# A change to a kernel

A Trainium2 kernel in raw Bass. Each change is traced through the code before it is run; then its result is given, and at the end why.

## The inputs

From the reference program:

~~~python
D_MODEL = 1024
BATCH = 1
SEQ = 512
DEPTH = 2
GRID_W = 64
CTX_LEN = 256
HEAD_DIM = 64
N_Q_HEADS = 8
N_KV_HEADS = 2
GQA_GROUP = N_Q_HEADS // N_KV_HEADS
ATTN_WIDTH = N_Q_HEADS * HEAD_DIM
KV_WIDTH = N_KV_HEADS * HEAD_DIM
CONV_GROUPS = 4
CONV_WIDTH = CONV_GROUPS * 64
CONV_K = 3
FOURIER_GROUPS = 4
FOURIER_GROUP_DIM = 64
FOURIER_WIDTH = FOURIER_GROUPS * FOURIER_GROUP_DIM
N_BRANCHES = 3
D_FF = 4 * D_MODEL
Q_BLOCK = 128
ROPE_THETA = 10000.0
ROPE_HALF = HEAD_DIM // 2
EPS = 1e-6
N_MOD = 6
OFF_B = 0
OFF_C = OFF_B + CONV_WIDTH
OFF_X = OFF_C + CONV_WIDTH
OFF_F = OFF_X + CONV_WIDTH
OFF_Q = OFF_F + FOURIER_WIDTH
OFF_K = OFF_Q + ATTN_WIDTH
OFF_V = OFF_K + KV_WIDTH
OFF_G = OFF_V + KV_WIDTH
IN_WIDTH = OFF_G + N_BRANCHES * D_MODEL
N_EVEN = (DEPTH + 1) // 2
N_ODD = DEPTH // 2
CONF_WIDTH = D_MODEL // 2
CONF_KERNEL = 31
LRU_WIDTH = D_MODEL // 2
LRU_HEADS = 8
LRU_HEAD_DIM = LRU_WIDTH // LRU_HEADS
LRU_CONV = 4
LRU_C = 8.0
AB_OUT = CONF_WIDTH + LRU_WIDTH
def setup_inputs(seed=0):
    out = dict(first_inputs(seed))
    for name, value in second_inputs(seed + 1).items():
        if name != "x":
            out[name + "_2"] = value
    return out
def setup_inputs(seed=0):
    import zlib
    import numpy as np
    out = dict(_drawn_inputs(seed))
    spreads = {}
    factors = {'ctx': 2.874,
     'g_q': 8.0,
     'g_k': 8.0,
     'conf_ln_b_2': 3.896,
     'lru_b_a_2': 22.341,
     'lru_b_x_2': 8.0}
    for name, (base, spread) in spreads.items():
        noise = np.random.default_rng([zlib.crc32(name.encode()), seed]).standard_normal(out[name].shape)
        drawn = base * np.exp(spread * noise) if base else spread * noise
        out[name] = __import__('jax').numpy.asarray(drawn.astype(out[name].dtype))
    for name, factor in factors.items():
        out[name] = (out[name] * factor).astype(out[name].dtype)
    return out
~~~

## The kernel

This version passes the check below. Parts that the changes do not touch are left out, as marked.

~~~python
from contextlib import ExitStack
import numpy as np
import concourse.bass as bass
from concourse import mybir
F32 = mybir.dt.float32
F32R = mybir.dt.float32r
ALU = mybir.AluOpType
ACT = mybir.ActivationFunctionType
AX_X = mybir.AxisListType.X
P = 128
D = 1024
KB = D // P
SEQ = 512
CTX = 256
DEPTH = 2
HEAD = 64
N_HEADS = 8
# ... lines 18 to 20 left out
EPS = 1e-6
R = 4
TILE = KB * P
# ... lines 24 to 48 left out
    cols, at = {}, 0
# ... lines 50 to 59 left out
        cols[name] = (at, n)
        at += n
    return cols, at
VCOL, N_VCOL = vector_columns()
def plan():
    steps, at = [], 0
    def add(kind, n, layer=0, stream="main"):
        nonlocal at
        steps.append((kind, layer, stream, at))
        at += n + 4 * MOD_GROUPS.get((kind, layer, stream), (0, 0, 0))[2]
# ... lines 70 to 93 left out
    add("pre_ffn", 0, 0)
# ... lines 95 to 104 stand in the diff
    add("ffn", FFN_TILES, 1)
    add("post_ffn", 0, 1)
    return steps, at
def stream_tiles(w):
    out = []
    def cols(m, first, n):
        part = m[:, first:first + n * P].reshape(KB, P, n, P)
        out.extend(part.transpose(2, 1, 0, 3).reshape(n, P, TILE))
# ... lines 113 to 129 left out
    def fill(layer, stream):
        w_in, of = w["w_in"][layer], HALF_GROUPS[layer, stream][0]
        for kind, i in fill_tiles(layer, stream):
# ... lines 133 to 142 left out
        for first, n in FFN_GROUPS:
# ... lines 144 to 151 left out
    for kind, layer, stream, at in plan()[0]:
        assert at == len(out), (kind, at, len(out))
        if (kind, layer, stream) in MOD_GROUPS:
# ... lines 155 to 196 left out
        elif kind == "mix_out":
            cols(w["ml_w_out_2"][0] if layer else w["ab_w_out_2"][0], 0, 8)
        elif kind == "ffn":
# ... lines 200 to 217 stand in the diff
    def put(name, v):
        at, n = VCOL[name]
# ... lines 220 to 268 left out
        self.n, self.i, self.per, self.at = {}, None, {}, {}
    def now(self, sem, more=0):
        n = self.n.get(id(sem), 0) + more
        if self.i is not None and id(sem) in self.per:
            return self.i * self.per[id(sem)] + n
        assert self.i is None or n - more == self.at.get(id(sem), 0), "a count that changes in a loop"
        return n
    def next(self, sem, n=1):
        self.n[id(sem)] = self.n.get(id(sem), 0) + n
        return self.now(sem)
    def enter(self, i, per):
        self.at = dict(self.n)
# ... lines 281 to 287 left out
def build(nc, ws, vecs, mats, ropes, x_in, ctx_in, bv_in, out, upto=None):
    steps, n_tiles = plan()
    if upto is not None:
        n_tiles = steps[upto][3]
        steps = steps[:upto]
    with ExitStack() as stack:
        def sb(name, shape, dt=F32):
            return stack.enter_context(nc.sbuf_tensor(name, shape, dt))
        def sem(name):
            return stack.enter_context(nc.semaphore(name))
# ... lines 298 to 302 left out
        h_hi = sb("h_hi", [P, KB, SEQ], F32R)
        h_lo = sb("h_lo", [P, KB, SEQ], F32R)
        y_hi = sb("y_hi", [P, KB, SEQ], F32R)
        y_lo = sb("y_lo", [P, KB, SEQ], F32R)
        z = sb("z", [P, 16, SEQ])
        kv = sb("kv", [P, 12, SEQ], F32R)
        scr = sb("scr", [P, 4, SEQ])
        vec = sb("vec", [P, N_VCOL])
# ... lines 311 to 316 left out
        mx = sb("mx", [P, 2, 4])
        small = sb("small", [P, 64])
# ... lines 319 to 324 stand in the diff
        causal = mat[:, 4 * P:5 * P]
        kvf = kv[:, :, :].rearrange("p a b -> p (a b)")
# ... lines 327 to 330 left out
        v_lo = kvf[:, 6 * nk:8 * nk].rearrange("p (k g d) -> p k g d", k=KT_ALL, g=2)
# ... lines 332 to 338 stand in the diff
            return vec[:, VCOL[name][0] + i:VCOL[name][0] + i + 1]
# ... lines 340 to 344 left out
        s_bv = sem("v_bias_loaded")
        w_hi_ready = sem("w_hi_ready")
        w_ready = sem("w_ready")
        tile_done = sem("tile_done")
        post = sem("post")
# ... lines 350 to 353 left out
        t_ready = sem("t_ready")
        hi_ready = sem("hi_ready")
        lo_ready = sem("lo_ready")
# ... lines 357 to 363 left out
        s_q = sem("q_ready")
        s_st = sem("scores_t_ready")
        s_exp = sem("exp_ready")
        s_p = sem("p_ready")
        s_pv = sem("pv_done")
        s_on = sem("o_read")
# ... lines 370 to 374 left out
        s_qn = sem("q_normed")
# ... lines 376 to 379 left out
        s_gate_read = sem("fill_read_by_scalar")
        s_fill_read = sem("fill_read_by_vector")
        s_part = sem("branch_part_done")
        s_turned = sem("v_turned")
# ... lines 384 to 387 left out
        s_act = sem("activated")
# ... lines 389 to 394 stand in the diff
        s_qk_hi = sem("qk_upper_ready")
        s_prod = sem("weights_ready")
        s_prod_hi = sem("weights_upper_ready")
        s_den = sem("denominator_ready")
        s_den_sq = sem("denominator_squared")
        s_total = sem("head_total_ready")
# ... lines 401 to 437 left out
        class Fill:
            def __init__(self, layer, stream, first, shares):
# ... lines 440 to 454 left out
                    if due is not None and (kind == "gate" or t == len(self.tiles) - 1):
# ... lines 456 to 463 left out
                total = sum(cost[kind] for kind, _ in self.tiles)
# ... lines 465 to 486 left out
        def rows_read(fl, half):
            t = fl.tiles.index(("mod", 2 * half))
            return fl.reader[fl.job[t]][1]
# ... lines 490 to 495 stand in the diff
            return small[:, 24 + 8 * (n % 3):24 + 8 * (n % 3) + w]
        turn = [None]
        def grouped(eng, n, first, body, C, per=None, size=R):
            turns = n // size
            turn[0] = None
            if first + turns * size + LEAD > n_tiles:
                turns -= 1
            if turns > 1:
                with eng.Fori(0, turns, 1) as i:
                    C.enter(i, per or {})
                    turn[0] = i
                    for u in range(size):
                        body(first + u, u, i * size)
                    C.leave(turns)
                turn[0] = None
            else:
                turns = 0
            for u in range(turns * size, n):
                body(first + u, u, 0)
        def at(ap, block, off):
            if isinstance(off, int):
                return ap[:, block, :]
            return ap[:, bass.ds(off + block, 1), :].rearrange("p o n -> p (o n)")
        @block.sync
        def _(sp):
            sp.dma_start(vec[:, :], vecs).then_inc(s_vec, 16)
            sp.dma_start(raw[:, 0, :], ws[0]).then_inc(loaded[0], 16)
            sp.dma_start(mat[:, :], mats).then_inc(s_mat, 16)
            for t in range(1, R):
# ... lines 525 to 530 stand in the diff
                    sp.wait_ge(w_ready, i * R + (u + 1))
                    sp.dma_start(raw[:, u, :], ws[bass.ds(i * R + (R + u), 1)].rearrange("o p n -> (o p) n"))\
                        .then_inc(loaded[u], 16)
            for t in range((groups + 1) * R, n_tiles):
                sp.wait_ge(w_ready, t - R + 1)
                sp.dma_start(raw[:, t % R, :], ws[t]).then_inc(loaded[t % R], 16)
            sp.wait_ge(s_final, 1)
            sp.dma_start(out.rearrange("(k p) t -> p k t", p=P), x[:, :, :]).then_inc(s_out, 16)
            sp.wait_ge(s_out, 16)
        @block.scalar
        def _(act):
            C = Counts()
            def split(c, off=0):
                t = c + LEAD
                if isinstance(off, int) and t >= n_tiles:
                    return
                act.wait_ge(loaded[t % R], off * (16 // R) + 16 * (t // R + 1))
                act.wait_ge(tile_done, off + (t + 1))
                nc.scalar.activation(w_hi[:, t % R, :], raw[:, t % R, :], ACT.Copy).then_inc(w_hi_ready, 1)
            def done(c, off=0):
                act.wait_ge(tile_done, off + (c + 1 + R))
# ... lines 552 to 586 left out
            def biased(c, off, o, func, column):
                nc.scalar.activation(o, ring[:, c % R, :], func, bias=column).then_inc(evac, 1)
            def col(name, i, off):
                at0 = VCOL[name][0] + i
                return vec[:, at0:at0 + 1] if isinstance(off, int) else vec[:, bass.ds(off + at0, 1)]
# ... lines 592 to 609 left out
            def lru(first):
# ... lines 611 to 630 left out
                for b in range(4):
                    act.wait_ge(s_act, 5 + b)
                    nc.scalar.activation(z[:, 8 + b, :], z[:, 8 + b, :], ACT.Exp, scale=decay[:, b:b + 1])\
                        .then_inc(s_act, 1)
                for b in range(4):
                    act.wait_ge(t_ready, C.next(t_ready))
                    nc.scalar.activation(scr[:, b, :], scr[:, b, :], ACT.Sqrt).then_inc(s_act, 1)
            def mix_out(first):
                def body(c, u, off):
                    split(c, off)
                    done(c, off)
                    nc.scalar.activation(at(z, u, off), ring[:, c % R, :], ACT.Copy).then_inc(evac, 1)
                grouped(act, KB, first, body, C)
            def ffn(first):
                def body(c, u, off):
# ... lines 646 to 649 left out
                    done(c, off)
# ... lines 651 to 668 stand in the diff
                biased(first, 0, scr[:, 0, :], ACT.Identity, v("ml_bg"))
# ... lines 670 to 673 left out
                nc.scalar.activation(scr[f_rows, 1, :], scr[f_rows, 1, :], ACT.Ln, bias=mat[f_rows, 0:1])\
                    .then_inc(s_act, 1)
            def own_wait():
                act.wait_ge(s_row, C.next(s_row))
# ... lines 678 to 692 stand in the diff
                    q, k = z[s, h // 2, :], z[s, 4 + h // 2, :]
                    for o, src, scale in ((kv[s, b, :], q, 1.0), (kv[other, b, :], q, 1.0),
                                          (kv[s, b + 2, :], k, HEAD ** -0.5), (kv[0:HEAD, b + 3, :], k, HEAD ** -0.5)):
                        nc.scalar.activation(o, src, ACT.Copy, scale=scale).then_inc(s_qk_hi, 1)
                def exponentials(h, n):
                    act.wait_ge(s_diag, C.next(s_diag))
                    j = n * P
# ... lines 700 to 706 stand in the diff
                    k = C.now(s_prod) - prod0 - 1
                    if k >= 2:
# ... lines 709 to 730 stand in the diff
                exponentials(0, 1)
# ... lines 732 to 738 stand in the diff
                        if n < 2:
                            exponentials(h, n + 2)
                        elif h + 1 < N_HEADS:
# ... lines 742 to 757 stand in the diff
                T, src, s = length(stream), x_of(stream), int(stream == "ctx")
# ... lines 759 to 784 left out
            def v_upper(stream):
                T = length(stream)
                act.wait_ge(s_turned, C.next(s_turned))
                kt = 0 if stream == "main" else SEQ // P
                nc.scalar.activation(v_hi[:, kt:kt + T // P, :, 0:HEAD].rearrange("p k g d -> p (k g) d"),
                                     bank[3][:, :T].rearrange("p (k d) -> p k d", d=HEAD),
                                     ACT.Copy).then_inc(hi_ready, 1)
# ... lines 792 to 986 left out
            for n, (kind, layer, stream, first) in enumerate(steps):
# ... lines 988 to 1023 left out
                    ffn(first)
                elif kind == "ml_qk":
# ... lines 1026 to 1035 stand in the diff
        def _(pe):
            C = Counts()
            def three(o, a_hi, a_lo, b_hi, b_lo, start, stop):
                nc.tensor.matmul(o, a_hi, b_hi, start=start, stop=False)
                nc.tensor.matmul(o, a_hi, b_lo, start=False, stop=False)
                return nc.tensor.matmul(o, a_lo, b_hi, start=False, stop=stop)
            def ready(c, off=0):
                pe.wait_ge(w_ready, off + (c + 1))
                pe.wait_ge(post, off + (c + 1))
            def w(c, k, n=P):
                return w_hi[:, c % R, k * n:(k + 1) * n], w_lo[:, c % R, k * n:(k + 1) * n]
# ... lines 1047 to 1110 left out
            def v_turned(stream, at_post):
                T = length(stream)
                pe.wait_ge(post, at_post)
                for tt in range(T // P):
                    s = slice(tt * P, (tt + 1) * P)
                    m = nc.tensor.matmul(bank[3][:, s], z[:, 13, s], ident, start=True, stop=True)
                m.then_inc(s_turned, 1)
# ... lines 1118 to 1403 left out
            def plain(n, first, a_hi, a_lo, split_first=KB):
                k0 = C.now(lo_ready)
                C.next(lo_ready, split_first)
                def body(c, u, off):
                    ready(c, off)
                    product(c, SEQ, a_hi, a_lo, before=blocks_ready(k0) if u == 0 and split_first else None)
                grouped(pe, n, first, body, C)
            def lru(first):
# ... lines 1412 to 1428 left out
                pe.sem_inc(tile_done, 1)
            def ffn(first):
                k0 = C.now(lo_ready)
                C.next(lo_ready, KB)
                def body(c, u, off):
# ... lines 1434 to 1438 left out
                    def hidden(k):
                        if pos == 2 * n and k >= n - 2:
# ... lines 1441 to 1465 stand in the diff
                                         ident[0:8, 0:8], start=True, stop=True)
                m.then_inc(s_col, 1)
                pe.wait_ge(s_col, C.next(s_col, 2))
# ... lines 1469 to 1481 stand in the diff
                        pe.wait_ge(s_qk_hi, 4 * (h + 1))
                        pe.wait_ge(s_q, C.next(s_q, 2))
                    k = C.next(s_st) - st0 - 1
                    if k >= 2:
# ... lines 1486 to 1544 stand in the diff
            pe.wait_ge(consts, 2)
            for kind, layer, stream, first in steps:
# ... lines 1547 to 1549 left out
                elif kind == "roots":
                    pe.wait_ge(root_ready, C.now(root_ready))
# ... lines 1552 to 1574 left out
                elif kind == "mix_out":
# ... lines 1576 to 1588 stand in the diff
                    ff(stream, first)
        @block.vector
        def _(dve):
            C = Counts()
            def step(ins, sem=dve_own):
                ins.then_inc(sem, 1)
                dve.wait_ge(sem, C.next(sem))
            def issue(ins, sem=dve_own):
                ins.then_inc(sem, 1)
                return C.next(sem)
            def posted():
                dve.sem_inc(post, 1)
                C.next(post)
            def done(c, off=0):
                dve.wait_ge(tile_done, off + (c + 1 + R))
            def f(ap):
                return ap.bitcast(F32)
            def lower_w(c, off=0):
                t = c + LEAD
                if isinstance(off, int) and t >= n_tiles:
                    return
                u = t % R
                dve.wait_ge(w_hi_ready, off + (t + 1))
                nc.vector.tensor_tensor(w_lo[:, u, :], raw[:, u, :], f(w_hi[:, u, :]), ALU.subtract).then_inc(w_ready, 1)
# ... lines 1613 to 1694 left out
            def v_lower(stream):
                T = length(stream)
                kt = 0 if stream == "main" else SEQ // P
                dve.wait_ge(hi_ready, C.next(hi_ready))
                step(nc.vector.tensor_tensor(v_lo[:, kt:kt + T // P, :, 0:HEAD].rearrange("p k g d -> p (k g) d"),
                                             bank[3][:, :T].rearrange("p (k d) -> p k d", d=HEAD),
                                             f(v_hi[:, kt:kt + T // P, :, 0:HEAD].rearrange("p k g d -> p (k g) d")),
                                             ALU.subtract), lo_ready)
# ... lines 1703 to 1998 left out
            def passed(n, first):
                def body(c, u, off):
                    lower_w(c, off)
                    dve.wait_ge(evac, C.next(evac))
                    posted()
                grouped(dve, n, first, body, C, {evac: R, post: R})
            def conformer(first):
# ... lines 2006 to 2018 left out
                for pair_ in ((0, 1), (2, 3)):
                    written = {}
                    for back in range(width):
                        for b in pair_:
# ... lines 2023 to 2025 left out
                            else:
                                dve.wait_ge(dve_own, written[b])
                                ins = nc.vector.scalar_tensor_tensor(o[:, back:], z[:, b, 0:SEQ - back], w_col,
# ... lines 2029 to 2034 left out
            def lru(first):
                lower_w(first)
                for pair_ in ((0, 1), (2, 3)):
                    written = {}
                    for back in range(4):
                        for b in pair_:
# ... lines 2041 to 2043 left out
                            else:
                                dve.wait_ge(dve_own, written[b])
                                ins = nc.vector.scalar_tensor_tensor(o[:, back:], z[:, 8 + b, 0:SEQ - back], w_col,
# ... lines 2047 to 2130 left out
            def ml_gates(first):
# ... lines 2132 to 2134 left out
                dve.sem_inc(s_row, 1)
                dve.wait_ge(s_act, C.next(s_act))
# ... lines 2137 to 2141 left out
                step(nc.vector.tensor_tensor(xv[0:8, 3, :], g, run, ALU.subtract))
                step(nc.vector.tensor_tensor_scan(scr[0:8, 2, :], scr[0:8, 3, :], xv[0:8, 3, :], 0.0, ALU.add, ALU.max))
# ... lines 2144 to 2164 stand in the diff
                    dve.wait_ge(s_qk_hi, C.next(s_qk_hi, 4))
                    issue(nc.vector.tensor_tensor(kv[0:HEAD, b + 1, :], z[s, h // 2, :], f(kv[s, b, :]), ALU.subtract), s_q)
                    issue(nc.vector.scalar_tensor_tensor(kv[other, b + 2, :], z[s, 4 + h // 2, :], HEAD ** -0.5,
# ... lines 2168 to 2174 stand in the diff
                    issue(nc.vector.tensor_tensor(scr[:, n % 2, j], xv[:, h % 2, j], causal, ALU.add), s_diag)
                def weights(h, n):
                    dve.wait_ge(s_exp, C.next(s_exp, 2 if n < 3 else 1))
                    dve.wait_ge(s_st, C.next(s_st))
                    k = 4 * h + n
                    if k >= 2:
                        dve.wait_ge(s_p, p0 + k - 1)
# ... lines 2182 to 2184 left out
                def lower_part(h, n):
                    dve.wait_ge(s_prod_hi, C.next(s_prod_hi))
# ... lines 2187 to 2201 stand in the diff
                weights(0, 0)
                for k in range(4 * N_HEADS):
                    h, n = divmod(k, 4)
# ... lines 2205 to 2232 stand in the diff
            step(nc.vector.memset(eps[:, :], EPS), consts)
# ... lines 2234 to 2257 left out
            step(nc.vector.scalar_tensor_tensor(a_, a_, 2.0, r_, ALU.mult, ALU.mult))
# ... lines 2259 to 2264 stand in the diff
                    lower_w(first)
# ... lines 2266 to 2306 left out
                elif kind == "mix_out":
# ... lines 2308 to 2322 stand in the diff
def arrays_of(inputs):
    w = {k: np.asarray(a) for k, a in inputs.items()}
# ... lines 2325 to 2340 left out
~~~

## The check

Each version is built for the chip and then run in the instruction-level simulator with its race detector on. The run must end, and the outputs must be finite and agree with the reference within bounds. A version can fail by a data race, a semaphore race, a deadlock, NaN or inf, wrong values, a read of memory that it has not written, or a refusal by the build. The simulator fills memory that was never written with NaN and refuses most reads of bytes that still belong to an earlier tile.

## Change 1, to the kernel above

~~~diff
--- before.py
+++ after.py
@@ -95,10 +95,9 @@
     add("ffn", FFN_TILES, 0)
     add("post_ffn", 0, 0)
     add("pre_mix", 0, 1)
-    add("ml_qk", 16)
     add("ml_gates", 1)
-    add("ml_v", 8)
-    add("mlstm", 0)
+    add("ml_qk", 9)
+    add("mlstm", 15)
     add("mix_out", 8, 1)
     add("post_mix", 0, 1)
     add("pre_ffn", 0, 1)
@@ -200,18 +199,17 @@
             ffn(w["ffn_w_gate_2"][layer], w["ffn_w_up_2"][layer], w["ffn_w_down_2"][layer])
         elif kind == "ml_qk":
             cols(w["ml_w_in_2"][0], 0, 8)
-            cols(w["ml_w_in_2"][0], 2 * D, 8)
+            cols(w["ml_w_in_2"][0], D, 1)
+        elif kind == "mlstm":
+            for h in range(1, 8):
+                cols(w["ml_w_in_2"][0], D + h * P, 1)
+                cols(w["ml_w_in_2"][0], 2 * D + (h - 1) * P, 1)
+            cols(w["ml_w_in_2"][0], 2 * D + 7 * P, 1)
         elif kind == "ml_gates":
             t = np.zeros((D, P), np.float32)
             t[:, 0:8] = w["ml_w_in_2"][0][:, 3 * D:3 * D + 8]
             t[:, 32:40] = w["ml_w_in_2"][0][:, 3 * D + 8:3 * D + 16]
             cols(t, 0, 1)
-        elif kind == "ml_v":
-            v = w["ml_w_in_2"][0][:, D:2 * D]
-            for half in range(2):
-                for kk in range(0, KB, 2):
-                    part = v[kk * P:(kk + 2) * P, half * 512:(half + 1) * 512]
-                    out.append(part.reshape(2, P, 512).transpose(1, 0, 2).reshape(P, TILE))
     return np.ascontiguousarray(np.stack(out), dtype=np.float32)
 def vector_table(w):
     t = np.zeros((P, N_VCOL), np.float32)
@@ -319,6 +317,8 @@
         eps = sb("eps", [P, 1])
         decay = sb("decay", [P, 4])
         ones_r = sb("ones_r", [P, P], F32R)
+        v_bias = sb("v_bias", [P, 8])
+        o_bias = sb("o_bias", [P, 8])
         bank = [stack.enter_context(nc.psum_tensor(f"bank{i}", [P, SEQ], F32)) for i in range(4, 8)]
         ring = stack.enter_context(nc.psum_tensor("ring", [P, R, SEQ], F32))
         ones, ident, head_ones, rot = (mat[:, i * P:(i + 1) * P] for i in range(4))
@@ -332,7 +332,10 @@
         xv = xc[:, :, :].rearrange("p a b -> p (a b)").rearrange("p (a b) -> p a b", b=SEQ)
         gate_rows = slice(32, 40)
         row = (xv[gate_rows, 2, :], xv[gate_rows, 3, :])
-        thr_row, den_row, den_sq_row = xv[96:97, 2, :], xv[96:97, 3, :], xv[HEAD:HEAD + 1, 3, :]
+        one_row = slice(0, 1)
+        thr_row, den_row = xv[one_row, 2, :], xv[one_row, 3, :]
+        def v_parts(y, h):
+            return y[:, h // 4:8:2, h % 4 * P:(h % 4 + 1) * P]
         def head_out(h):
             return z[:, h // 2 + 4 * (h % 2), :]
         def v(name, i=0):
@@ -389,6 +392,8 @@
         s_lam = sem("decay_ready")
         s_row = sem("gate_rows_ready")
         s_col = sem("gate_columns_ready")
+        s_copied = sem("row_copied")
+        s_gated = sem("numerator_gated")
         s_bc = sem("row_spread")
         s_diag = sem("diagonal_ready")
         s_thr = sem("threshold_ready")
@@ -490,6 +495,11 @@
         def gate_read(fl, i):
             t = fl.tiles.index(("gate", i))
             return fl.reader[fl.job[t]][1]
+        def fill_bank(h, i):
+            job = 1 + 3 * h + (0 if h == 7 else i)
+            return bank[2][:, :] if job % 2 else ring[:, 3, :]
+        def turned_bank(h):
+            return bank[2][:, :] if 3 * h % 2 else ring[:, 3, :]
         def head_root(n, w):
             return small[:, 8 * (n % 3):8 * (n % 3) + w]
         def head_rstd(n, w):
@@ -525,6 +535,8 @@
                 sp.dma_start(raw[:, t, :], ws[t]).then_inc(loaded[t], 16)
             sp.dma_start(xc[:, :, :], ctx_in.rearrange("(k p) t -> p k t", p=P)).then_inc(s_ctx, 16)
             sp.dma_start(x[:, :, :], x_in.rearrange("(k p) t -> p k t", p=P)).then_inc(s_in, 16)
+            for h in range(N_HEADS):
+                sp.dma_start(v_bias[:, h:h + 1], bv_in[0:1, h * P:(h + 1) * P].rearrange("o p -> p o")).then_inc(s_bv, 16)
             groups = n_tiles // R - 1
             with sp.Fori(0, groups, 1) as i:
                 for u in range(R):
@@ -651,18 +663,6 @@
                     act.wait_ge(post, off + (c - 2 + R))
                     nc.scalar.activation(scr[:, pos // 2 % 2, :], ring[:, c % R, :], ACT.Silu).then_inc(evac, 1)
                 grouped(act, FFN_TILES, first, body, C, size=24)
-            def ml_qk(first):
-                act.dma_start(xv[0:1, 0:2, :], bv_in.rearrange("o (a n) -> o a n", a=2)).then_inc(s_bv, 16)
-                def qk_body(c, u, off):
-                    split(c, off)
-                    done(c, off)
-                    biased(c, off, at(z, u, off), ACT.Identity, col("ml_b", u, off))
-                def o_body(c, u, off):
-                    split(c, off)
-                    done(c, off)
-                    biased(c, off, at(z, 8 + u, off), ACT.Sigmoid, col("ml_b", 8 + u, off))
-                grouped(act, 8, first, qk_body, C)
-                grouped(act, 8, first + 8, o_body, C)
             def ml_gates(first):
                 split(first)
                 done(first)
@@ -678,15 +678,19 @@
             def step(ins):
                 ins.then_inc(act_own, 1)
                 act.wait_ge(act_own, C.next(act_own))
-            def ml_v(first):
-                for half in range(2):
-                    for n in range(4):
-                        split(first + 4 * half + n)
-                    done(first + 4 * half + 3)
-                    for tt in range(4):
-                        nc.scalar.activation(y_hi[:, 2 * tt + half, :], bank[tt][:, :], ACT.Copy).then_inc(hi_ready, 1)
-            def mlstm():
-                e0, prod0 = C.now(s_exp), C.now(s_prod)
+            def ml_qk(first):
+                def qk_body(c, u, off):
+                    split(c, off)
+                    done(c, off)
+                    biased(c, off, at(z, u, off), ACT.Identity, col("ml_b", u, off))
+                grouped(act, 8, first, qk_body, C)
+                c = first + 8
+                split(c)
+                done(c)
+                act.wait_ge(s_bv, 16 * 8)
+                biased(c, 0, z[:, 15, :], ACT.Identity, v_bias[:, 0:1])
+            def mlstm(first):
+                prod0 = C.now(s_prod)
                 def query_key_parts(h):
                     b, lo0 = 4 * (h % 2), h % 2 * HEAD
                     s, other = slice(lo0, lo0 + HEAD), slice(HEAD - lo0, P - lo0)
@@ -700,7 +704,7 @@
                     a_col, e = small[:, n * 8 + h:n * 8 + h + 1], scr[:, n % 2, :]
                     nc.scalar.activation(e[:, j:j + P], e[:, j:j + P], ACT.Exp, bias=a_col).then_inc(s_exp, 1)
                     if n < 3:
-                        nc.scalar.activation(e[:, j + P:], bank[2 * (h % 2)][:, j + P:], ACT.Exp, bias=a_col)\
+                        nc.scalar.activation(e[:, j + P:], xv[:, h % 2, j + P:], ACT.Exp, bias=a_col)\
                             .then_inc(s_exp, 1)
                 def upper_part(n):
                     act.wait_ge(s_prod, C.next(s_prod))
@@ -709,22 +713,36 @@
                         act.wait_ge(s_pv, C.now(s_pv) + k - 1)
                     j = slice(n * P, SEQ)
                     nc.scalar.activation(kv[:, 8 + 2 * (k % 2), j], scr[:, 2 + k % 2, j], ACT.Copy).then_inc(s_prod_hi, 1)
-                def numerator(h):
+                def numerator_square(h):
                     act.wait_ge(s_pv, C.now(s_pv) + 4 * (h + 1))
-                    act.wait_ge(s_q, C.now(s_q) + 2 * min(h + 2, N_HEADS))
-                    nc.scalar.activation(head_out(h), ring[:, 2, :], ACT.Copy).then_inc(s_on, 1)
                     nc.scalar.activation(xv[:, h % 2, :], ring[:, 2, :], ACT.Square).then_inc(s_on, 1)
-                def denominator(h):
-                    act.wait_ge(s_den, h + 1)
-                    if h:
-                        act.wait_ge(s_total, h)
-                    nc.scalar.activation(den_sq_row, den_row, ACT.Square, scale=float(np.sqrt(P * EPS)))\
-                        .then_inc(s_den_sq, 1)
                 def row_copy(h):
                     act.wait_ge(s_bc, C.next(s_bc))
                     if h >= 2:
                         act.wait_ge(s_total, h - 1)
-                    nc.scalar.activation(xv[:, h % 2, :], bank[2 * (h % 2)][:, :], ACT.Copy).then_inc(s_act, 1)
+                    nc.scalar.activation(xv[:, h % 2, :], bank[0][:, :], ACT.Copy).then_inc(s_copied, 1)
+                def v_upper(h):
+                    act.wait_ge(s_turned, C.next(s_turned))
+                    nc.scalar.activation(v_parts(y_hi, h), turned_bank(h).rearrange("p (t d) -> p t d", d=P), ACT.Copy)\
+                        .then_inc(hi_ready, 1)
+                def fill(h, n):
+                    if h == 7 and n > 1:
+                        return
+                    t = 2 * h + n // 2
+                    c = first + t
+                    if n % 2 == 0:
+                        split(c)
+                        return
+                    done(c)
+                    if t % 2 or h == 7:
+                        nc.scalar.activation(z[:, 8 + h, :], fill_bank(h, 1), ACT.Tanh, bias=o_bias[:, h:h + 1],
+                                             scale=0.5).then_inc(s_gate_read, 1)
+                    else:
+                        nc.scalar.activation(z[:, 15, :], fill_bank(h, 0), ACT.Identity, bias=v_bias[:, h + 1:h + 2])\
+                            .then_inc(s_gate_read, 1)
+                    if n == 3:
+                        v_upper(h + 1)
+                v_upper(0)
                 query_key_parts(0)
                 row_copy(0)
                 exponentials(0, 0)
@@ -732,7 +750,7 @@
                 for h in range(N_HEADS):
                     for n in range(4):
                         if n == 0 and h:
-                            numerator(h - 1)
+                            numerator_square(h - 1)
                         if n == 2 and h + 1 < N_HEADS:
                             row_copy(h + 1)
                         upper_part(n)
@@ -742,16 +760,15 @@
                             exponentials(h + 1, n - 2)
                         if n == 0:
                             if h:
-                                denominator(h - 1)
-                            nc.scalar.activation(thr_row, bank[3][96:97, :], ACT.Exp).then_inc(s_thr, 1)
+                                act.wait_ge(s_den, h)
+                            nc.scalar.activation(thr_row, bank[3][HEAD:HEAD + 1, :], ACT.Exp).then_inc(s_thr, 1)
                         if n == 1 and h + 1 < N_HEADS:
                             query_key_parts(h + 1)
-                numerator(N_HEADS - 1)
-                denominator(N_HEADS - 1)
-                C.next(s_q, 2 * N_HEADS)
+                        fill(h, n)
+                numerator_square(N_HEADS - 1)
                 C.next(s_pv, 4 * N_HEADS)
                 act.wait_ge(s_total, N_HEADS)
-                nc.scalar.activation(small[:, 32:64], bank[1][:, 0:32], ACT.Sqrt, scale=1.0 / P)\
+                nc.scalar.activation(small[:, 32:64], bank[1][:, 0:32], ACT.Sqrt, scale=4.0 / P)\
                     .then_inc(root_ready, 1)
                 upper(N_HEADS, head_out, lambda k: h_hi[:, k, :])
             def norm(layer, stream, first, part):
@@ -1026,10 +1043,8 @@
                     ml_qk(first)
                 elif kind == "ml_gates":
                     ml_gates(first)
-                elif kind == "ml_v":
-                    ml_v(first)
                 elif kind == "mlstm":
-                    mlstm()
+                    mlstm(first)
                 elif kind == "ff":
                     ff(layer, stream, first)
         @block.tensor
@@ -1441,25 +1456,32 @@
                             pe.wait_ge(post, off + (c - 2 * (n - k) + 2 + R))
                     product(c, SEQ, y_hi, y_lo, range(n), before=hidden)
                 grouped(pe, FFN_TILES, first, body, C, size=24)
-            def ml_v(first):
-                pe.wait_ge(s_bv, 16)
-                for half in range(2):
-                    if half:
-                        pe.wait_ge(lo_ready, C.next(lo_ready, 4))
-                    for n in range(4):
-                        c = first + 4 * half + n
-                        ready(c)
-                        for tt in range(4):
-                            s = slice(tt * P, (tt + 1) * P)
-                            if n == 0:
-                                nc.tensor.matmul(bank[tt][:, :], ones[0:1, :], xv[0:1, half, :], start=True, stop=False)
-                            for r in range(2):
-                                m = three(bank[tt][:, :], h_hi[:, 2 * n + r, s], h_lo[:, 2 * n + r, s],
-                                          *w(c, r, SEQ), False, n == 3 and r == 1)
-                        m.then_inc(tile_done, 1)
             def mlstm(first):
-                pe.wait_ge(lo_ready, C.next(lo_ready, 4))
                 pe.wait_ge(post, first + R)
+                gate0, fill0 = C.now(s_gate_read), C.now(s_fill_read)
+                def v_turned(h):
+                    if h:
+                        pe.wait_ge(s_gate_read, gate0 + 2 * h - 1)
+                    for tt in range(4):
+                        s = slice(tt * P, (tt + 1) * P)
+                        m = nc.tensor.matmul(turned_bank(h)[:, s], z[:, 15, s], ident, start=True, stop=True)
+                    m.then_inc(s_turned, 1)
+                def fill(h, steps):
+                    for s in steps:
+                        t, k = 2 * h + s // 8, s % 8
+                        c, gate = first + t, t % 2 or h == 7
+                        if k == 0:
+                            pe.wait_ge(w_ready, c + 1)
+                            if h == 7:
+                                pe.wait_ge(s_gate_read, gate0 + 14)
+                            elif gate:
+                                pe.wait_ge(s_fill_read, fill0 + h + 1)
+                            elif h:
+                                pe.wait_ge(s_gate_read, gate0 + 2 * h)
+                        m = three(fill_bank(h, t % 2), *w(c, k), h_hi[:, k, :], h_lo[:, k, :], k == 0, k == 7)
+                        if k == 7:
+                            m.then_inc(tile_done, 1)
+                v_turned(0)
                 pe.wait_ge(s_row, C.next(s_row, 2))
                 for tt in range(4):
                     m = nc.tensor.matmul(bank[0][:, tt * 8:tt * 8 + 8], xv[0:8, 3, tt * P:(tt + 1) * P],
@@ -1469,13 +1491,11 @@
                 def spread(h):
                     if h:
                         pe.wait_ge(s_thr, C.next(s_thr))
-                    if h >= 2:
-                        pe.wait_ge(s_exp, e0 + 7 * (h - 1))
-                    for i in range(2):
-                        m = nc.tensor.matmul((bank[2 * (h % 2)], bank[3])[i][:, :],
-                                             ident[gate_rows, 32 + h:33 + h].to_broadcast([8, P]), row[i],
-                                             start=True, stop=True)
-                    m.then_inc(s_bc, 1)
+                        pe.wait_ge(s_copied, h)
+                    nc.tensor.matmul(bank[0][:, :], ident[gate_rows, 32 + h:33 + h].to_broadcast([8, P]), row[0],
+                                     start=True, stop=True)
+                    nc.tensor.matmul(bank[3][HEAD:96, :], ident[gate_rows, 32 + h:33 + h].to_broadcast([8, 32]), row[1],
+                                     start=True, stop=True).then_inc(s_bc, 1)
                 def score_t(h, n):
                     b = 4 * (h % 2)
                     if n == 0:
@@ -1486,59 +1506,69 @@
                         pe.wait_ge(s_prod, k - 1)
                     keys, o = slice(n * P, (n + 1) * P), ring[:, k % 2, n * P:]
                     nc.tensor.matmul(o, kv[:, b + 2, keys], kv[:, b, n * P:], start=True, stop=False)
-                    nc.tensor.matmul(o, kv[0:HEAD, b + 3, keys], kv[0:HEAD, b + 1, n * P:], start=False, stop=True)\
+                    nc.tensor.matmul(o, kv[:, b + 3, keys], kv[:, b + 1, n * P:], start=False, stop=True)\
                         .then_inc(s_st, 1)
                 def values(h, n):
                     k = C.next(s_p)
                     pe.wait_ge(s_prod_hi, k - p0)
                     pe.wait_ge(s_p, k)
+                    if n == 0:
+                        pe.wait_ge(s_fill_read, fill0 + h + 1)
                     if n == 0 and h:
-                        pe.wait_ge(s_on, C.next(s_on, 2))
+                        pe.wait_ge(s_on, C.next(s_on))
+                        pe.wait_ge(s_gated, h)
                         pe.wait_ge(s_den, h)
                     b = 8 + 2 * ((k - p0 - 1) % 2)
                     vb, vc = 2 * n + h // 4, slice(h % 4 * P, (h % 4 + 1) * P)
                     j = slice(n * P, SEQ)
                     three(ring[:, 2, j], y_hi[:, vb, vc], y_lo[:, vb, vc], kv[:, b, j], kv[:, b + 1, j], n == 0, n == 3)
-                    nc.tensor.matmul(ring[:, 3, j], ones_r[:, :], kv[:, b, j], start=n == 0, stop=False)
-                    nc.tensor.matmul(ring[:, 3, j], ones_r[:, :], kv[:, b + 1, j], start=False, stop=n == 3)\
+                    nc.tensor.matmul(bank[3][0:32, j], ones_r[:, 0:32], kv[:, b, j], start=n == 0, stop=False)
+                    nc.tensor.matmul(bank[3][0:32, j], ones_r[:, 0:32], kv[:, b + 1, j], start=False, stop=n == 3)\
                         .then_inc(s_pv, 1)
                 def total(h):
                     pe.wait_ge(s_den_sq, h + 1)
                     for tt in range(4):
-                        o, t = bank[1][:, 4 * h + tt:4 * h + tt + 1], slice(tt * P, (tt + 1) * P)
-                        nc.tensor.matmul(o, xv[:, h % 2, t], ones[:, 0:1], start=True, stop=False)
-                        m = nc.tensor.matmul(o, den_sq_row[:, t], ones[HEAD:HEAD + 1, 0:1], start=False, stop=True)
+                        m = nc.tensor.matmul(bank[1][:, 4 * h + tt:4 * h + tt + 1],
+                                             xv[:, h % 2, tt * P:(tt + 1) * P], ones[:, 0:1], start=True, stop=True)
                     m.then_inc(s_total, 1)
-                st0, p0, e0 = C.now(s_st), C.now(s_p), C.now(s_exp)
+                st0, p0 = C.now(s_st), C.now(s_p)
                 spread(0)
                 score_t(0, 0)
                 score_t(0, 1)
                 for h in range(N_HEADS):
+                    more = h + 1 < N_HEADS
                     for n in range(4):
                         if n < 2:
                             score_t(h, n + 2)
-                        elif h + 1 < N_HEADS:
+                        elif more:
                             score_t(h + 1, n - 2)
+                        if more:
+                            fill(h, (range(6), range(6, 8), range(8, 12), range(12, 16))[n])
+                        elif n < 2:
+                            fill(h, (range(6), range(6, 8))[n])
                         if n == 1 and h:
                             total(h - 1)
+                        if n == 3 and more:
+                            v_turned(h + 1)
                         values(h, n)
-                        if n == 0 and h + 1 < N_HEADS:
+                        if n == 0 and more:
                             spread(h + 1)
-                pe.wait_ge(s_on, C.next(s_on, 2))
+                C.next(s_on)
                 total(N_HEADS - 1)
                 C.next(s_thr)
                 C.next(s_exp, 7 * N_HEADS)
                 C.next(root_ready)
+                C.next(s_gate_read, 15)
+                C.next(s_fill_read, 8)
                 pe.wait_ge(s_rstd, C.next(s_rstd))
                 for h in range(N_HEADS):
                     if h >= 4:
-                        pe.wait_ge(s_qn, C.now(s_qn) + h - 3)
+                        pe.wait_ge(lo_ready, C.now(lo_ready) + h - 3)
                     for tt in range(4):
                         m = nc.tensor.matmul(bank[h % 4][:, tt * P:(tt + 1) * P],
                                              small[:, 4 * h + tt:4 * h + tt + 1].to_broadcast([P, P]), ident,
                                              start=True, stop=True)
                     m.then_inc(s_rspread, 1)
-                C.next(s_qn, N_HEADS)
             pe.sem_inc(tile_done, R)
             pe.wait_ge(s_mat, 16)
             pe.wait_ge(lo_ready, C.next(lo_ready))
@@ -1576,13 +1606,10 @@
                     plain(8, first, *((h_hi, h_lo) if layer else (y_hi, y_lo)))
                 elif kind == "ffn":
                     ffn(first)
+                elif kind == "ml_gates":
+                    plain(1, first, h_hi, h_lo)
                 elif kind == "ml_qk":
-                    plain(8, first, h_hi, h_lo)
-                    plain(8, first + 8, h_hi, h_lo, 0)
-                elif kind == "ml_gates":
-                    plain(1, first, h_hi, h_lo, 0)
-                elif kind == "ml_v":
-                    ml_v(first)
+                    plain(9, first, h_hi, h_lo, 0)
                 elif kind == "mlstm":
                     mlstm(first)
                 elif kind == "ff":
@@ -2144,21 +2171,10 @@
                 step(nc.vector.tensor_scalar(row[0], scr[0:8, 2, :], -1.0, None, ALU.mult))
                 step(nc.vector.scalar_tensor_tensor(row[1], scr[0:8, 2, :], -1.0, run, ALU.mult, ALU.subtract))
                 dve.sem_inc(s_row, 1)
-            def ml_v(first):
-                for half in range(2):
-                    for n in range(4):
-                        lower_w(first + 4 * half + n)
-                    for tt in range(4):
-                        dve.wait_ge(hi_ready, C.next(hi_ready))
-                        b = 2 * tt + half
-                        step(nc.vector.tensor_tensor(y_lo[:, b, :], bank[tt][:, :], f(y_hi[:, b, :]), ALU.subtract),
-                             lo_ready)
-                    for n in range(4):
-                        posted()
-            def mlstm():
+            def mlstm(first):
                 dve.wait_ge(s_col, C.next(s_col))
                 step(nc.vector.tensor_copy(small[:, 0:32], bank[0][:, 0:32]), s_col)
-                st0, prod0 = C.now(s_st), C.now(s_prod)
+                prod0 = C.now(s_prod)
                 def query_key_parts(h):
                     b, lo0 = 4 * (h % 2), h % 2 * HEAD
                     s, other = slice(lo0, lo0 + HEAD), slice(HEAD - lo0, P - lo0)
@@ -2168,7 +2184,7 @@
                                                          f(kv[s, b + 2, :]), ALU.mult, ALU.subtract), s_q)
                 def diagonal(h, n):
                     if n == 0:
-                        dve.wait_ge(s_act, C.next(s_act))
+                        dve.wait_ge(s_copied, h + 1)
                     if 4 * h + n >= 2:
                         dve.wait_ge(s_prod, 4 * h + n - 1 + prod0)
                     j = slice(n * P, (n + 1) * P)
@@ -2187,15 +2203,36 @@
                     k, j = 4 * h + n, slice(n * P, SEQ)
                     b = 8 + 2 * (k % 2)
                     issue(nc.vector.tensor_tensor(kv[:, b + 1, j], scr[:, 2 + k % 2, j], f(kv[:, b, j]), ALU.subtract), s_p)
-                def denominator(h):
+                def numerator(h):
                     dve.wait_ge(s_pv, C.next(s_pv, 4))
                     dve.wait_ge(s_thr, C.next(s_thr))
-                    if h:
-                        dve.wait_ge(s_den_sq, h)
-                    total = ring[96:97, 3, :]
+                    total = bank[3][one_row, :]
                     step(nc.vector.tensor_tensor(den_row, total, thr_row, ALU.max))
-                    issue(nc.vector.scalar_tensor_tensor(den_row, total, -1.0, den_row, ALU.mult, ALU.max), s_den)
-                p0 = C.now(s_p)
+                    step(nc.vector.scalar_tensor_tensor(den_row, total, -1.0, den_row, ALU.mult, ALU.max), s_den)
+                    dve.wait_ge(s_on, C.next(s_on))
+                    dve.wait_ge(s_gate_read, gate0 + (2 * h + 2 if h < 7 else 15))
+                    issue(nc.vector.scalar_tensor_tensor(head_out(h), z[:, 8 + h, :], 1.0, ring[:, 2, :],
+                                                         ALU.add, ALU.mult), s_gated)
+                def denominator(h):
+                    step(nc.vector.scalar_tensor_tensor(den_row, den_row, float(P * EPS), den_row, ALU.mult, ALU.mult))
+                    sq = xv[one_row, h % 2, :]
+                    issue(nc.vector.tensor_tensor(sq, sq, den_row, ALU.add), s_den_sq)
+                def v_lower(h):
+                    dve.wait_ge(hi_ready, C.next(hi_ready))
+                    issue(nc.vector.tensor_tensor(v_parts(y_lo, h), turned_bank(h).rearrange("p (t d) -> p t d", d=P),
+                                                  f(v_parts(y_hi, h)), ALU.subtract), s_fill_read)
+                def fill(h, n):
+                    if h == 7 and n > 1:
+                        return
+                    if n % 2 == 0:
+                        lower_w(first + 2 * h + n // 2)
+                    if n == 3:
+                        v_lower(h + 1)
+                p0, gate0 = C.now(s_p), C.now(s_gate_read)
+                v_lower(0)
+                for b in (0, 4):
+                    step(nc.vector.memset(f(kv[HEAD:P, b + 1, :]), 0.0))
+                    step(nc.vector.memset(f(kv[HEAD:P, b + 3, :]), 0.0))
                 query_key_parts(0)
                 diagonal(0, 0)
                 diagonal(0, 1)
@@ -2205,28 +2242,34 @@
                     if k + 1 < 4 * N_HEADS:
                         weights((k + 1) // 4, (k + 1) % 4)
                     if n == 0 and h:
-                        denominator(h - 1)
+                        numerator(h - 1)
                     if k + 2 < 4 * N_HEADS:
                         diagonal((k + 2) // 4, (k + 2) % 4)
                     lower_part(h, n)
+                    if n == 0 and h:
+                        denominator(h - 1)
                     if n == 1 and h + 1 < N_HEADS:
                         query_key_parts(h + 1)
+                    fill(h, n)
+                numerator(N_HEADS - 1)
                 denominator(N_HEADS - 1)
+                dve.sem_inc(post, 15)
+                C.next(post, 15)
+                C.next(s_gate_read, 15)
                 dve.wait_ge(root_ready, C.next(root_ready))
                 issue(nc.vector.reciprocal(small[:, 0:32], small[:, 32:64]), s_rstd)
-                for n in range(N_HEADS + 2):
+                for n in range(N_HEADS + 1):
                     if n < N_HEADS:
                         dve.wait_ge(s_rspread, C.next(s_rspread))
+                        if n == 0:
+                            dve.wait_ge(s_gated, N_HEADS)
                         o = head_out(n)
-                        scaled = issue(nc.vector.scalar_tensor_tensor(o, o, v("head_g", n), bank[n % 4][:, :],
-                                                                      ALU.mult, ALU.mult), s_qn)
-                    if 1 <= n <= N_HEADS:
-                        o = head_out(n - 1)
-                        dve.wait_ge(s_qn, scaled - (1 if n < N_HEADS else 0))
-                        issue(nc.vector.tensor_tensor(o, o, z[:, 8 + n - 1, :], ALU.mult), t_ready)
-                    if n >= 2:
+                        nc.vector.scalar_tensor_tensor(o, o, v("head_g", n), bank[n % 4][:, :], ALU.mult, ALU.mult)\
+                            .then_inc(t_ready, 1)
+                        C.next(t_ready)
+                    if n:
                         dve.wait_ge(hi_ready, C.next(hi_ready))
-                        issue(nc.vector.tensor_tensor(h_lo[:, n - 2, :], head_out(n - 2), f(h_hi[:, n - 2, :]),
+                        issue(nc.vector.tensor_tensor(h_lo[:, n - 1, :], head_out(n - 1), f(h_hi[:, n - 1, :]),
                                                       ALU.subtract), lo_ready)
             dve.sem_inc(post, R)
             C.next(post, R)
@@ -2259,6 +2302,7 @@
             step(nc.vector.tensor_scalar(r_, lam, -1.0, 0.0, ALU.mult, ALU.max))
             step(nc.vector.tensor_tensor(a_, a_, r_, ALU.add))
             step(nc.vector.tensor_scalar(decay[:, :], a_, -8.0, None, ALU.mult))
+            step(nc.vector.tensor_scalar(o_bias[:, :], vec[:, VCOL["ml_b"][0] + 8:VCOL["ml_b"][0] + 16], 0.5, None, ALU.mult))
             for kind, layer, stream, first in steps:
                 if kind == "mod":
                     mg = ModGroups(kind, layer, stream, first)
@@ -2308,15 +2352,12 @@
                     mix_out(first)
                 elif kind == "ffn":
                     ffn(first)
-                elif kind == "ml_qk":
-                    passed(8, first)
-                    passed(8, first + 8)
                 elif kind == "ml_gates":
                     ml_gates(first)
-                elif kind == "ml_v":
-                    ml_v(first)
+                elif kind == "ml_qk":
+                    passed(9, first)
                 elif kind == "mlstm":
-                    mlstm()
+                    mlstm(first)
                 elif kind == "ff":
                     ff(layer, stream, first)
             dve.sem_inc(s_final, 1)
~~~

### Trace

1. Hunks in order.
- `plan`: gates 1, qk 9, mlstm 15 tiles, where it was 16+1+8.
- `stream_tiles`: q/k and V head 0, then V(h), O(h-1) pairs, last O(7).
- Buffers: new `v_bias`, `o_bias`; `thr_row` and `den_row` move to partition 0; `v_parts` is added.
- Semaphores `s_copied`, `s_gated`; helpers `fill_bank`, `turned_bank` over bank[2] and ring 3.
- Sync: eight `v_bias` loads.
- ACT: new `ml_qk`; `ml_v` gone; `fill`, `v_upper`, Tanh gate, Sqrt scale 4/P.
- PE: `v_turned`, `fill`, spread to bank[0] and bank[3][64:96], scores over 128 rows, denominator in bank[3][0:32], shorter `total`.
- DVE: `numerator`, `denominator`, `v_lower`, memsets, `post` by 15, shorter tail.
- Dispatch lines follow.

2. Tile stream. The total was 25 and is 1+9+15 = 25, so later `first` values and group alignment stay. For mlstm, list entry 2(h-1) is V(h) and 2(h-1)+1 is O(h-1). `fill(h)` uses t=2h for V(h+1) and 2h+1 for O(h); t=14 is O(7). Biases `v_bias[:, h+1]` and `o_bias[:, h]` match.

3. `ml_qk` counts. PE and DVE run n=9: two loop turns of 4 and one remainder tile. ACT runs 8 grouped tiles (two turns) and one by hand. `evac` gets 9 and DVE consumes 9. ACT waits `s_bv` for 16*8, the full sum of eight loads, so no partial DMA count can pass it. With the gates first, the eight `lo_ready` splits are taken by `plain(1, first, h_hi, h_lo)` and `ml_qk` passes 0. The eight removed `ml_v` `lo_ready` increments go with PE's two waits of four.

4. Does the weight ring stay fed? ACT `split(c)` sits at n=0 and n=2, `done(c)` at n=1 and n=3. DVE calls `lower_w` for the same tiles. `split` needs tile_done t+1, which with the initial R means tile t-4 is finished. The value of `LEAD` is in left-out lines; for 1 to 3 the needed tile is no later than the preceding one. PE's `w_ready` c+1 is then raised before its first step. The 15 `tile_done` match `sem_inc(post, 15)`.

5. Fill banks. Jobs run turned(0)=0, V(1)=1, O(0)=2, turned(1)=3, V(2)=4 and so on; odd goes to bank[2], even to ring 3.
- Job 2 reuses job 0's bank and waits `s_fill_read` fill0+1, from `v_lower(0)`.
- Job 3 reuses job 1's and waits gate0+1, the V read.
- Job 4 reuses job 2's and waits gate0+2, the Tanh.
- Middle, h=4: V at job 13 waits gate0+8, O at 14 waits fill0+5, turned(5)=15 waits gate0+9.
- Last: h=7 gives job 22 in ring 3 and waits gate0+14, the read of job 20.
Each reader precedes its reuser.

6. z[:, 15]. ACT rewrites it at (h,1) after `done` of tile 2h. Matmuls complete in order, and `v_turned(h)` was issued before that tile's end, so the old V is consumed. At h=7 the Tanh takes the block after `v_turned(7)`. For the q/k blocks, `head_out(0)`=z[0] is written at DVE (1,0), after DVE waited `s_qk_hi` for head 1 at (0,1); that orders ACT's last read of z[0].

7. Bank 3 is shared: PE writes the denominator in partitions 0-31 while ACT may still read partition 64. The Trainium skill's PSUM page puts both the collision and the zero region at bank × 32-partition quadrant, so these do not collide. `spread(h+1)` with start=True falls between values n=0 and n=1 but clears quadrant 2 only; the open sum in quadrant 0 keeps its bits. DVE's read of row 0 finishes before `s_den`, which `values(h+1,0)` waits for. Reuse of row 64 waits `s_thr`.

8. bank[0]. The gate columns are copied out before PE passes `s_col`. `spread(h)` waits `s_copied` h, so the preceding row copy has ended. `exponentials` now reads `xv`; each first waits `s_diag`, and the diagonal waited `s_copied`, so ACT's own write is complete. `row_copy(h)` waits `s_total` h-1, releasing the squares of head h-2.

9. Numerator chain at (h,0): PE finishes values of h-1, ACT squares ring 2, DVE waits `s_on` and then reads ring 2, PE waits `s_gated`. ACT and DVE reads of that bank are therefore ordered. DVE needs gate0+2h from ACT's (h-1,3), earlier in ACT's stream. One doubt is DVE's base for `s_on`: it newly calls `C.next(s_on)`, while earlier users of that semaphore, and of `s_gate_read` through `Fill`, are in left-out lines. The printed lines cannot show that DVE's and PE's counts agree with them.

10. Cycle hunt at (h,3). ACT waits for tile 2h+1 and `s_turned`. PE reaches them after `score_t(h+1,1)`, which needs 4h+4 products; DVE made the last at k=4h+2, from exponentials issued at ACT (h,1). DVE blocks in `v_lower(h+1)` only after `lower_part(h,3)`. At (h,1) PE's `total(h-1)` needs `s_den_sq`, issued by DVE at k=4h after the upper part ACT has already made. No cycle forms.

11. Arithmetic. Tanh(0.5x+0.5b)+1 is twice the sigmoid. Sqrt scale 4/P doubles the root, and the reciprocal halves it back. Adding P·EPS·den² to row 0 before the partition sum equals the former extra matmul. PE writes token-major values, and `v_parts` places token block t at y block h//4+2t, which `values` reads as `vb`.

12. Scores use kv rows 64-127 of b+1 and b+3. They are zeroed for b=0 and 4 before the first `s_q`, and no later printed write touches them; 0·0 adds nothing. Are the memsets legal for an F32R operand? They write through `f(...)`, a float32 view. Zero needs no rounding, but whether the builder demands an F32R producer is not stated by the Trainium skill. The new scalar_tensor_tensor operations have at most one PSUM input; their SBUF pairs start in one quadrant.

13. Tail. PE reuses bank[h%4] after `lo_ready` h-3, issued behind the scaling of head h-4. DVE's subtraction waits `hi_ready`, which follows `t_ready`. h_hi is rewritten only after `s_rspread`, behind all fills. `row[0]` at partitions 32-39 is untouched by the new rows at partition 0, and `den_row` overwrites xv[0, 3] only after `s_col`.

14. Weighing: no fault follows from printed lines. The riskiest new access is the denominator sharing bank 3 with the threshold row, closed by `bank[3][HEAD:96, :]` lying in another quadrant and by `pe.wait_ge(s_den, h)`. The residual risks are semaphore bases in unseen lines and the float32 memset under an F32R matmul. The forecast is a pass.

Verdict before the run: it passes the check (chance of passing: 69 in 100).

### Result

The version passed the check. It also gave the right result on a Trainium2 chip.

## Why change 1 passed

A near version deadlocked:

~~~text
DeadlockException: Deadlock detected!
simulate(): machine quiescent with 54 timeline(s) still parked — deadlock:
  core 0 I-15275: parked on SemWait { wait: SyncWait { sync_type: semaphore, id: 138, ant_name: Some("q_normed"), wait_mode: sem_ge_imm, wait_value: Some(17), wait_reg: None }, receive_overhead_ns: 29 }
  core 0 I-22156: parked on SemWait { wait: SyncWait { sync_type: semaphore, id: 168, ant_name: Some("rstd_spread"), wait_mode: sem_ge_imm, wait_value: Some(33), wait_reg: None }, receive_overhead_ns: 7 }
[cut]
~~~

From that version to this one:

~~~diff
--- before.py
+++ after.py
@@ -1564,5 +1564,5 @@
                 for h in range(N_HEADS):
                     if h >= 4:
-                        pe.wait_ge(s_qn, C.now(s_qn) + h - 3)
+                        pe.wait_ge(lo_ready, C.now(lo_ready) + h - 3)
                     for tt in range(4):
                         m = nc.tensor.matmul(bank[h % 4][:, tt * P:(tt + 1) * P],
@@ -1570,5 +1570,4 @@
                                              start=True, stop=True)
                     m.then_inc(s_rspread, 1)
-                C.next(s_qn, N_HEADS)
             pe.sem_inc(tile_done, R)
             pe.wait_ge(s_mat, 16)
~~~

The easiest place to break is the final loop that spreads the reciprocal roots. Head `h` reuses `bank[h % 4]`, which the Vector scaling of head `h-4` still reads, while the change moves that scaling's increment from `s_qn` to `t_ready`. The passing line is `pe.wait_ge(lo_ready, C.now(lo_ready) + h - 3)`. At `h = 4` it asks for one new `lo_ready`. That comes from the subtraction for head 0, which waits `hi_ready`; the upper split behind it follows `t_ready` of that scaling. The increment is issued at Vector trip `n = 1`, before the Vector engine needs the fifth spread, so no cycle forms.

The near version kept `pe.wait_ge(s_qn, C.now(s_qn) + h - 3)`, although the Vector loop no longer raises `s_qn`. I-15275 is parked on `q_normed` at 17, which is base 16 plus 1 at `h = 4`. I-22156 is parked on `rstd_spread` at 33, likely the Vector wait for the fifth spread over a base of 28. The rule comes from the code and the message: a wait needs an increment that some engine still issues.

The trace in hindsight. The forecast was right. Step 13 decided it: "PE reuses bank[h%4] after `lo_ready` h-3, issued behind the scaling of head h-4", and its chain through `hi_ready` and `t_ready` holds on recount. It did not mention that `s_qn` loses its increments in this loop, which is what the near version shows. Step 4 rested partly on the left-out value of `LEAD`, and step 9 left the bases of `s_on` and `s_gate_read` open. The pass settles those for the simulated run, and settles that the build accepts the float32 memset under the F32R matmul of step 12. The chip also gave the right result.

To carry over. When a change moves an engine's increment to another semaphore, find every wait and count on the old one, and check that the replacement wait is raised after the read that frees the bank and before the raising engine needs the waiter.
